# A change to a kernel

A Trainium2 kernel in Tile. Each change is traced through the code before it is run; then its result is given, and at the end why.

## The inputs

From the reference program:

~~~python
D_MODEL = 1024
BATCH = 1
SEQ = 256
DEPTH = 2
RMS_EPS = 1e-6
SSD_WIDTH = D_MODEL
SSD_HEAD_DIM = 64
SSD_HEADS = SSD_WIDTH // SSD_HEAD_DIM
SSD_GROUPS = 2
SSD_HEADS_PER_GROUP = SSD_HEADS // SSD_GROUPS
SSD_STATE = 64
SSD_CONV = 4
SSD_CHUNK = 128
SSD_CONV_DIM = SSD_WIDTH + 2 * SSD_GROUPS * SSD_STATE
GLA_HEADS = 8
GLA_VALUE_WIDTH = D_MODEL
GLA_KEY_WIDTH = D_MODEL // 2
GLA_HEAD_K = GLA_KEY_WIDTH // GLA_HEADS
GLA_HEAD_V = GLA_VALUE_WIDTH // GLA_HEADS
GLA_GATE_RANK = 16
GLA_GATE_NORMALIZER = 16.0
GLA_CHUNK = 64
EVEN_SPLITS = (SSD_WIDTH, SSD_CONV_DIM, SSD_HEADS, GLA_KEY_WIDTH, GLA_KEY_WIDTH, GLA_VALUE_WIDTH, GLA_GATE_RANK, GLA_VALUE_WIDTH)
EVEN_IN_WIDTH = sum(EVEN_SPLITS)
EVEN_MIX_WIDTH = SSD_WIDTH + GLA_VALUE_WIDTH
MOBA_HEADS = 16
MOBA_HEAD_DIM = 64
MOBA_WIDTH = MOBA_HEADS * MOBA_HEAD_DIM
MOBA_BLOCK = 256
MOBA_TOPK = 3
MOBA_Q_CHUNK = 32
ODD_IN_WIDTH = 4 * MOBA_WIDTH
N_EVEN = (DEPTH + 1) // 2
N_ODD = DEPTH // 2
def setup_inputs(seed: int = 0) -> dict:
    key = jax.random.key(seed)
    ks = jax.random.split(key, 20)
    nrm = jax.random.normal
    f32 = jnp.float32
    dt_init = jnp.exp(jax.random.uniform(ks[6], (N_EVEN, SSD_HEADS), f32, np.log(1e-3), np.log(1e-1)))
    return {
        'x': nrm(ks[0], (BATCH, SEQ, D_MODEL), f32),
        'even_norm': 1.0 + 0.02 * nrm(ks[1], (N_EVEN, D_MODEL), f32),
        'even_w_in': nrm(ks[2], (N_EVEN, D_MODEL, EVEN_IN_WIDTH), f32) * D_MODEL ** -0.5,
        'even_conv_w': nrm(ks[3], (N_EVEN, SSD_CONV, SSD_CONV_DIM), f32) * SSD_CONV ** -0.5,
        'even_conv_b': 0.02 * nrm(ks[4], (N_EVEN, SSD_CONV_DIM), f32),
        'even_a_log': jnp.log(jax.random.uniform(ks[5], (N_EVEN, SSD_HEADS), f32, 1.0, 16.0)),
        'even_dt_bias': dt_init + jnp.log(-jnp.expm1(-dt_init)),
        'even_d_skip': 1.0 + 0.1 * nrm(ks[7], (N_EVEN, SSD_HEADS), f32),
        'even_ssd_norm': 1.0 + 0.02 * nrm(ks[8], (N_EVEN, SSD_WIDTH), f32),
        'even_gate_w2': nrm(ks[9], (N_EVEN, GLA_GATE_RANK, GLA_KEY_WIDTH), f32) * GLA_GATE_RANK ** -0.5,
        'even_gate_b': 0.1 * nrm(ks[10], (N_EVEN, GLA_KEY_WIDTH), f32),
        'even_gla_norm': 1.0 + 0.02 * nrm(ks[11], (N_EVEN, GLA_HEAD_V), f32),
        'even_w_out': nrm(ks[12], (N_EVEN, EVEN_MIX_WIDTH, D_MODEL), f32) * EVEN_MIX_WIDTH ** -0.5,
        'odd_norm': 1.0 + 0.02 * nrm(ks[13], (N_ODD, D_MODEL), f32),
        'odd_w_in': nrm(ks[14], (N_ODD, D_MODEL, ODD_IN_WIDTH), f32) * D_MODEL ** -0.5,
        'odd_w_out': nrm(ks[15], (N_ODD, MOBA_WIDTH, D_MODEL), f32) * MOBA_WIDTH ** -0.5,
        'final_norm': 1.0 + 0.02 * nrm(ks[16], (D_MODEL,), f32),
    }
def setup_inputs(seed=0):
    import zlib
    import numpy as np
    out = dict(_drawn_inputs(seed))
    spreads = {}
    factors = {'even_conv_b': 4.038,
     'even_ssd_norm': 5.808,
     'even_gate_b': 3.917,
     'even_gla_norm': 7.981,
     'odd_norm': 8.0,
     'final_norm': 2.857}
    for name, (base, spread) in spreads.items():
        noise = np.random.default_rng([zlib.crc32(name.encode()), seed]).standard_normal(out[name].shape)
        drawn = base * np.exp(spread * noise) if base else spread * noise
        out[name] = jnp.asarray(drawn.astype(out[name].dtype))
    for name, factor in factors.items():
        out[name] = (out[name] * factor).astype(out[name].dtype)
    return out
~~~

## The kernel

This version passes the check below. Parts that the changes do not touch are left out, as marked.

~~~python
import heapq
import numpy as np
import concourse.bass as bass
import concourse.tile as tile
from concourse import mybir
from concourse._compat import with_exitstack
F32 = mybir.dt.float32
F32R = mybir.dt.float32r
AF = mybir.ActivationFunctionType
ALU = mybir.AluOpType
AX = mybir.AxisListType
P = 128
T = 256
D = 1024
KB = D // P
EPS = 1e-6
NEG = -1e30
NW = 7
NWARM = 20
CUTS_A0 = tuple((k, 1) for k in range(8))
AHEAD = 4
DL = {"ss": 1350, "rb": 5000, "gt": 1500, "ac": 7300, "act": 2600, "lg": 2150, "ln": 2250, "cb": 12400,
      "pair0": 11900, "pair1": 9700, "gla0": 650, "glagap": 3650, "gla1": 3350, "gla2": 8700, "r2": 10000,
      "turn": 4150, "rb1": 4000, "at0": 2600, "at2": 4350, "at3": 1800, "gqk": 250}
ORDER_A = (8, 9, "a1", 0, 10, 1, 11, 2, 14, 3, 13, 5, 12, 4, 15, 16, 6, "a3", 7, 17, "a2", "a4")
GLA_NEEDS = ("a3", "a3", "a4", "a4")
C_EN, C_SN, C_ON = 0, 8, 16
C_CW, C_CB, C_GB, C_DS, C_GN = 24, 64, 74, 78, 86
C_DTB, C_AL = 87, 103
C_N = 119
M_ID, M_TRI, M_MASK, M_SEL = 0, 128, 384, 768
M_N = 784
@with_exitstack
def trunk(ctx, tc, xT_d, x_d, cst_d, mat_d, gw2_d, fn_d, wa_d, wb_d, wc_d, wv_d, wp_d, wf_d, out_d):
    nc = tc.nc
    V, S, G, TE = nc.vector, nc.scalar, nc.gpsimd, nc.tensor
    cpool = ctx.enter_context(tc.tile_pool(name="consts", bufs=1))
    wraw = ctx.enter_context(tc.tile_pool(name="wraw", bufs=4))
    whi = ctx.enter_context(tc.tile_pool(name="whi", bufs=NW))
    wlo = ctx.enter_context(tc.tile_pool(name="wlo", bufs=NW))
    big = ctx.enter_context(tc.tile_pool(name="big", bufs=1))
    tmp = ctx.enter_context(tc.tile_pool(name="tmp", bufs=2))
    sm = ctx.enter_context(tc.tile_pool(name="sm", bufs=2))
    psg = ctx.enter_context(tc.tile_pool(name="psg", bufs=4, space=bass.MemoryType.PSUM))
    psm = ctx.enter_context(tc.tile_pool(name="psm", bufs=4, space=bass.MemoryType.PSUM))
    ctx.enter_context(tc.manual_schedule(engines={mybir.EngineType.PE}))
    def pg(name):
        return psg.tile([P, 512], F32, name=name, tag="g")
    def pm(name):
        return psm.tile([P, 512], F32, name=name, tag="m")
    def fetch(src, kbs, cols, name):
        raw = wraw.tile([P, kbs, cols], F32, name="r_" + name, tag="raw")
        nc.sync.dma_start(raw, src)
        return raw
    def split(raw, kbs, cols, name):
        hi = whi.tile([P, kbs, cols], F32R, name="h_" + name, tag="hi")
        lo = wlo.tile([P, kbs, cols], F32R, name="l_" + name, tag="lo")
        S.activation(hi, raw, AF.Copy)
        V.tensor_sub(lo, raw, hi.bitcast(F32))
        return hi, lo
    pieces, index, got, raws = [], {}, [], []
    def plan(key, src, kbs, cols):
        index[key] = len(pieces)
        pieces.append((key, src, kbs, cols))
    def prefetch(end):
        for j in range(len(got), min(len(pieces), end)):
            k_, src, kbs, cols = pieces[j]
            name = "_".join(str(q_) for q_ in k_)
            if j >= len(raws):
                raws.append(fetch(src, kbs, cols, name))
            got.append(split(raws[j], kbs, cols, name))
    def need(key, oldest=None):
        i = index[key]
        prefetch(max(i + 1, min(i + AHEAD, index[oldest or key] + NW)))
        return got[i]
    def plan_tm(name, src):
        for q_ in range(4):
            plan((name, q_), src[:, 2 * q_:2 * q_ + 2, :], 2, src.shape[2])
    for k0, n_ in CUTS_A0:
        plan(("a0", k0), wa_d[0][:, k0:k0 + n_, :], n_, 416)
    for j in ORDER_A:
        if isinstance(j, str):
            plan_tm(j, wa_d[int(j[1])])
        else:
            plan(("b", j), wb_d[j], KB, P)
    for j in range(18, 26):
        plan(("b", j), wb_d[j], KB, P)
    for n in range(2):
        plan_tm(f"c1{n}", wc_d[n, 1])
    for n in range(2):
        plan_tm(f"c0{n}", wc_d[n, 0])
    for n in range(2):
        plan_tm(f"v{n}", wv_d[n])
    for j in range(24):
        plan(("p", j), wp_d[j], KB, P)
    for n in range(2):
        plan_tm(f"f{n}", wf_d[n])
    clock = {"now": 0.0, "seq": 0}
    waiting = []
    def spend(ns):
        clock["now"] += ns
    def spawn(gen, delay=0.0):
        clock["seq"] += 1
        heapq.heappush(waiting, (clock["now"] + delay, clock["seq"], gen))
    def step():
        _, _, gen = heapq.heappop(waiting)
        try:
            spawn(gen, next(gen))
        except StopIteration:
            pass
    def due():
        while waiting and waiting[0][0] <= clock["now"]:
            step()
    def drain():
        while waiting:
            clock["now"] = max(clock["now"], waiting[0][0])
            step()
    def mm(out, lhsT, rhs, start=True, stop=True):
        m, n = lhsT.shape[-1], 1
        for d_ in rhs.shape[1:]:
            n *= d_
        TE.matmul(out, lhsT, rhs, start=start, stop=stop)
        spend(max(m / 1.2, n / 2.4) if lhsT.dtype == F32R else 2 * max(m / 1.2, n / 1.2))
    def tr(out, in_):
        TE.transpose(out, in_, ident)
        spend(107)
    def mm3(ps, ahi, alo, bhi, blo, first, last):
        mm(ps, ahi, bhi, first, False)
        mm(ps, ahi, blo, False, False)
        mm(ps, alo, bhi, False, last)
        due()
    warm = cpool.tile([P, T], F32R, name="warm")
    V.memset(warm.bitcast(F32), 0.0)
    wps = pm("warmp")
    for _ in range(NWARM):
        TE.matmul(wps[:, 0:T], warm[:, 0:P], warm, start=True, stop=True)
    xT = big.tile([P, KB, T], F32, name="xT", tag="xT")
    cst = cpool.tile([P, C_N], F32, name="cst")
    mat = cpool.tile([P, M_N], F32, name="mat")
    gw2 = cpool.tile([16, 512], F32, name="gw2")
    nc.scalar.dma_start(cst, cst_d)
    j = 0
    for k0, n_ in CUTS_A0:
        nc.sync.dma_start(xT[:, k0:k0 + n_, :], xT_d[:, k0:k0 + n_, :])
        for k_, src, kbs, cols in pieces[j:j + (1 if j < len(CUTS_A0) - 1 else 3)]:
            raws.append(fetch(src, kbs, cols, "_".join(str(q_) for q_ in k_)))
        j += 1
    nc.sync.dma_start(mat, mat_d)
    nc.sync.dma_start(gw2, gw2_d)
    ident = mat[:, M_ID:M_ID + P]
    tri = [mat[:, M_TRI + P * i:M_TRI + P * i + P] for i in range(2)]
    mask = mat[:, M_MASK:M_MASK + 3 * P]
    ones = cpool.tile([P, 1], F32, name="ones")
    mhalf = cpool.tile([P, 2], F32, name="mhalf")
    V.memset(ones, 1.0)
    V.memset(mhalf, -0.5)
    scanm = big.tile([P, 16, 64], F32, name="scanm", tag="s3")
    G.memset(scanm, 1.0)
    G.memset(scanm[:, :, 0:1], 0.0)
    hhi = big.tile([P, KB, T], F32R, name="hhi", tag="hhi")
    hlo = big.tile([P, KB, T], F32R, name="hlo", tag="hlo")
    xsq = big.tile([P, KB, T], F32, name="xsq", tag="y")
    kb = 0
    for i, n_ in enumerate(n_ for _, n_ in CUTS_A0):
        for kb in range(kb, kb + n_):
            en = cst[:, C_EN + kb:C_EN + kb + 1]
            if kb % 2:
                S.activation(hhi[:, kb, :], xT[:, kb, :], AF.Copy, scale=en)
            else:
                V.tensor_scalar(hhi[:, kb, :], xT[:, kb, :], en, None, op0=ALU.mult)
            V.scalar_tensor_tensor(hlo[:, kb, :], xT[:, kb, :], en, hhi[:, kb, :].bitcast(F32),
                                   op0=ALU.mult, op1=ALU.subtract)
        kb += 1
        prefetch(i + 1)
    for k4 in range(4):
        sq, src = xsq[:, 2 * k4:2 * k4 + 2, :], xT[:, 2 * k4:2 * k4 + 2, :]
        if k4 % 2:
            S.activation(sq, src, AF.Square)
        else:
            G.tensor_tensor(sq, src, src, op=ALU.mult)
    for a, b, n_ in ((0, 2, 2), (4, 6, 2), (0, 4, 2), (0, 1, 1)):
        G.tensor_tensor(xsq[:, a:a + n_, :], xsq[:, a:a + n_, :], xsq[:, b:b + n_, :], op=ALU.add)
    def rms_from_sum(ss, n, width, name):
        v = sm.tile([P, n], F32, name=name + "_v", tag=name + "_v")
        r = sm.tile([P, n], F32, name=name, tag=name)
        V.tensor_scalar(v, ss, 1.0 / width, EPS, op0=ALU.mult, op1=ALU.add)
        G.tensor_tensor(r, v, mhalf[:, 0:n], op=ALU.pow)
        return r
    def colsum(sq, name):
        ps = pm(name)
        for tt in range(2):
            mm(ps[:, tt:tt + 1], sq[:, tt * P:tt * P + P], ones)
        return ps
    def row_bcast(cols, name):
        ps = pm(name)
        for tt, c in enumerate(cols):
            tr(ps[:, tt * P:tt * P + P], c.to_broadcast([P, P]))
        return ps
    rb = cpool.tile([P, T], F32, name="rb")
    rhalf, rsq, rsv, rsh = (cpool.tile([P, 2], F32, name=n_) for n_ in ("rhalf", "rsq", "rsv", "rsh"))
    env = {}
    v = big.tile([P, 2, D], F32, name="v", tag="v")
    gs = big.tile([P, 2, D], F32, name="gs", tag="gs")
    dtr = sm.tile([P, 2, 16], F32, name="dtr", tag="dtr", bufs=1)
    glr = sm.tile([P, 2, 16], F32, name="glr", tag="glr", bufs=1)
    def tm_evac(c, tt, ps):
        r = env["rcol"][:, tt:tt + 1]
        lo, hi = c * 416 - 32, c * 416 + 416 - 32
        if c == 0:
            V.scalar_tensor_tensor(dtr[:, tt, :], ps[:, 0:16], r, cst[:, C_DTB:C_DTB + 16], op0=ALU.mult, op1=ALU.add)
            V.tensor_scalar(glr[:, tt, :], ps[:, 16:32], r, None, op0=ALU.mult)
        vlo, vhi = max(lo, 0), min(hi, D)
        if vhi > vlo:
            S.activation(v[:, tt, vlo:vhi], ps[:, vlo - lo:vhi - lo], AF.Copy, scale=rsq[:, tt:tt + 1])
        glo, ghi = max(lo - D, 0), hi - D
        if ghi > glo:
            n = ghi - glo
            th = tmp.tile([P, 416], F32, name=f"gth{c}_{tt}", tag="t2")
            src = ps[:, glo + D - lo:ghi + D - lo]
            S.activation(th[:, 0:n], src, AF.Tanh, scale=rhalf[:, tt:tt + 1])
            V.scalar_tensor_tensor(gs[:, tt, glo:ghi], th[:, 0:n], 1.0, src, op0=ALU.add, op1=ALU.mult)
    def gemm_tm(name, hi8, lo8, cols, outs, cuts=((0, 2), (2, 2), (4, 2), (6, 2))):
        for q_, (k0, n_) in enumerate(cuts):
            hi, lo = need((name, k0 if name == "a0" else q_))
            for tt in range(2):
                for j in range(n_):
                    kb = k0 + j
                    mm3(outs[tt][:, 0:cols], hi8[:, kb, tt * P:tt * P + P], lo8[:, kb, tt * P:tt * P + P],
                        hi[:, j, :], lo[:, j, :], kb == 0, kb == KB - 1)
    def gemm_a(c):
        ps = [pg(f"pa{c}_{tt}") for tt in range(2)]
        cuts = CUTS_A0 if c == 0 else ((0, 2), (2, 2), (4, 2), (6, 2))
        gemm_tm(f"a{c}", hhi, hlo, 416, ps, cuts)
        return ps
    def gemm_fm(key, hi8, lo8, name):
        hi, lo = need(key)
        ps = pg(name)
        for kb in range(KB):
            mm3(ps[:, 0:T], hi[:, kb, :], lo[:, kb, :], hi8[:, kb, :], lo8[:, kb, :], kb == 0, kb == KB - 1)
        return ps[:, 0:T]
    def gemm_b(blk):
        return gemm_fm(("b", blk), hhi, hlo, f"pb{blk}")
    def st(name):
        return sm.tile([P, 2, 16], F32, name=name, tag=name, bufs=1)
    na, se, sd, s1, s2, sp, mx, dt, dta = (st(n) for n in ("na", "se", "sd", "s1", "s2", "sp", "mx", "dt", "dta"))
    cwh = cpool.tile([P, 50], F32, name="cwh")
    ea = cpool.tile([P, 16], F32, name="ea")
    acs = st("acs")
    acT = cpool.tile([16, T], F32, name="acT")
    ahl = cpool.tile([P, T], F32R, name="ahl")
    sel = cpool.tile([P, 16], F32R, name="sel")
    G.memset(ahl.bitcast(F32), 0.0)
    glT = cpool.tile([16, T], F32, name="glT")
    gab = big.tile([P, 4, T], F32, name="gab", tag="s0")
    gmn = big.tile([P, 4, T], F32, name="gmn", tag="s1")
    gcs = big.tile([P, 16, 64], F32, name="gcs", tag="s2")
    flat = lambda a: a.rearrange("p a b -> p (a b)")
    def co_first(ps):
        env["rcol"] = rcol = rms_from_sum(colsum(xsq[:, 0, :], "ss1")[:, 0:2], 2, D, "rcol")
        V.tensor_scalar(rhalf, rcol, 0.5, None, op0=ALU.mult)
        V.tensor_tensor(rsq, rcol, rcol, op=ALU.mult)
        V.tensor_scalar(rsv, rsq, 1.0 / P, None, op0=ALU.mult)
        V.tensor_scalar(rsh, rsq, 0.5, None, op0=ALU.mult)
        V.tensor_scalar(cwh, cst[:, C_CW:C_CW + 50], 0.5, None, op0=ALU.mult)
        S.activation(ea, cst[:, C_AL:C_AL + 16], AF.Exp)
        for tt in range(2):
            tm_evac(0, tt, ps[tt])
        yield DL["rb"]
        S.activation(rb, row_bcast([rcol[:, tt:tt + 1] for tt in range(2)], "rbp")[:, 0:T], AF.Copy)
        env["rb"] = True
        V.scalar_tensor_tensor(na, dtr, -1.0, dtr, op0=ALU.mult, op1=ALU.min)
        S.activation(se, na, AF.Exp)
        V.tensor_scalar(sd, se, 2.0, None, op0=ALU.add)
        V.reciprocal(sd, sd)
        V.tensor_tensor(s1, se, sd, op=ALU.mult)
        V.tensor_tensor(s2, s1, s1, op=ALU.mult)
# ... lines 277 to 279 left out
        V.scalar_tensor_tensor(sp, sp, 1.0, s1, op0=ALU.add, op1=ALU.mult)
        V.tensor_scalar(mx, dtr, 0.0, None, op0=ALU.max)
        V.scalar_tensor_tensor(dt, sp, 2.0, mx, op0=ALU.mult, op1=ALU.add)
# ... lines 283 to 285 left out
        for tt in range(2):
# ... lines 287 to 290 left out
        for tt in range(2):
# ... lines 292 to 298 left out
        for tt in range(2):
# ... lines 300 to 312 left out
        S.activation(gab, gab, AF.Exp, scale=-1.0)
        S.activation(gab, gab, AF.Ln, bias=1.0)
        yield DL["ln"]
        V.tensor_sub(gmn, gmn, gab)
        V.tensor_tensor_scan(flat(gcs), flat(scanm), flat(gmn), 0.0, op0=ALU.mult, op1=ALU.add)
        env["gcs"] = True
    xs = big.tile([P, KB, T], F32, name="xs", tag="xT")
    bc = big.tile([P, 2, T], F32, name="bc", tag="bc")
    pads = []
    for i in range(2):
        pd = cpool.tile([P, T + 4], F32, name=f"pad{i}")
        G.memset(pd[:, 0:4], 0.0)
        pads.append(pd)
    def co_conv(blk, ps):
# ... lines 327 to 330 left out
        u = tmp.tile([P, T], F32, name=f"cu{blk}", tag="t1a")
# ... lines 332 to 335 left out
        th = tmp.tile([P, T], F32, name=f"cth{blk}", tag="t1b")
        S.activation(th, u, AF.Tanh)
        dst = xs[:, blk, :] if blk < 8 else bc[:, blk - 8, :]
        V.scalar_tensor_tensor(dst, th, 1.0, u, op0=ALU.add, op1=ALU.mult)
# ... lines 340 to 344 left out
    y = big.tile([P, KB, T], F32, name="y", tag="y")
    def co_cb():
        yield DL["cb"]
        for g in range(2):
            r = slice(64 * g, 64 * g + 64)
            ps = pm(f"cb{g}")
            mm(ps[:, 0:T], bc[r, 0, 0:P], bc[r, 1, :])
            mm(ps[:, T:T + P], bc[r, 0, P:T], bc[r, 1, P:T])
            sb = big.tile([P, 3 * P], F32, name=f"cbT{g}", tag=f"cbT{g}")
            S.activation(sb, ps[:, 0:3 * P], AF.Copy)
            cbT.append(sb)
    def co_pair(blk):
        yield DL["pair0"]
        tp = pm(f"xtp{blk}")
        for tt in range(2):
            tr(tp[:, tt * P:tt * P + P], xs[:, blk, tt * P:tt * P + P])
        xdt = tmp.tile([P, 2, 2, 64], F32, name=f"xdt{blk}", tag="t1c")
        V.tensor_tensor(xdt, tp[:, 0:T].rearrange("p (a b c) -> p a b c", a=2, b=2),
                        dt[:, :, 2 * blk:2 * blk + 2][:, :, :, None].to_broadcast([P, 2, 2, 64]), op=ALU.mult)
        e = tmp.tile([P, 2, 3, P], F32, name=f"e{blk}", tag="t3")
# ... lines 365 to 372 left out
        S.activation(ef, ef, AF.Exp, scale=-1.0)
# ... lines 374 to 380 left out
        rows = [slice(64 * j, 64 * j + 64) for j in range(2)]
# ... lines 382 to 387 left out
    q = big.tile([P, 4, T], F32, name="q", tag="obhi")
    k = big.tile([P, 4, T], F32, name="k", tag="oblo")
# ... lines 390 to 392 left out
    def co_gla_qk():
# ... lines 394 to 396 left out
        e1 = big.tile([P, 16, 64], F32, name="e1", tag="s0")
        e2 = big.tile([P, 16, 64], F32, name="e2", tag="s1")
        e3 = big.tile([P, 16, 64], F32, name="e3", tag="s3")
        e4 = big.tile([P, 16, 64], F32, name="e4", tag="s4")
        dl = cpool.tile([P, 4, 4], F32, name="dl")
        V.tensor_tensor(e2, gcs, gcs[:, :, 32:33].to_broadcast(full), op=ALU.subtract)
        V.tensor_tensor(e4, gcs[:, :, 63:64].to_broadcast(full), gcs, op=ALU.subtract)
        S.activation(e1, e2, AF.Exp, scale=1.0 / 16)
        S.activation(e2, e2, AF.Exp, scale=-1.0 / 16)
        S.activation(e3, gcs, AF.Exp, scale=1.0 / 16)
        S.activation(e4, e4, AF.Exp, scale=1.0 / 16)
        S.activation(dl.rearrange("p a b -> p (a b)"), gcs[:, :, 63], AF.Exp, scale=1.0 / 16)
        env["gla"] = (e1, e2, e3, e4, dl)
        V.scalar_tensor_tensor(e1, qf, 0.125, e1, op0=ALU.mult, op1=ALU.mult)
        V.scalar_tensor_tensor(e3, qf, 0.125, e3, op0=ALU.mult, op1=ALU.mult)
        V.tensor_tensor(e2, kf, e2, op=ALU.mult)
        V.tensor_tensor(e4, kf, e4, op=ALU.mult)
        qs = big.tile([P, 4, 2, 64], F32, name="qs", tag="qs")
        ks = big.tile([P, 4, 2, 64], F32, name="ks", tag="ks")
# ... lines 416 to 422 left out
        env["ob"] = tuple(big.tile([P, KB, T], F32R, name=n_, tag=n_) for n_ in ("obhi", "oblo"))
        env["gqk"] = True
    def co_gla_pair(b):
        e1, e2, e3, e4, dl = env["gla"]
        qs, ks = env["qs"], env["ks"]
        rows = [slice(64 * j, 64 * j + 64) for j in range(2)]
        heads = [2 * b, 2 * b + 1]
        sps = [pm(f"gs{h}") for h in heads]
        blkv = lambda a, r, c0, n: a[r, 4 * b + c0:4 * b + c0 + n, :].rearrange("p a b -> p (a b)")
        for sp_, r in zip(sps, rows):
            mm(sp_[:, 0:P], blkv(e2, r, 0, 2), blkv(e1, r, 0, 2))
        for sp_, r in zip(sps, rows):
            mm(sp_[:, P:2 * P], ks[r, b, :, :].rearrange("p a b -> p (a b)"),
               qs[r, b, :, :].rearrange("p a b -> p (a b)"))
        for sp_, r in zip(sps, rows):
# ... lines 438 to 442 left out
        for h, sp_ in zip(heads, sps):
            sT = tmp.tile([P, 3, P], F32, name=f"sT{h}", tag="t1d")
# ... lines 445 to 451 left out
        for h, sT in zip(heads, sTs):
# ... lines 453 to 457 left out
            sq = tmp.tile([P, T], F32, name=f"osq{h}", tag="t1e")
            ss = sm.tile([P, 2], F32, name=f"oss{h}", tag="oss")
# ... lines 460 to 462 left out
            rr = sm.tile([P, 2], F32, name=f"rr{h}", tag="rr")
# ... lines 464 to 467 left out
            ob = tmp.tile([P, T], F32, name=f"ob{h}", tag="t1f")
            for tt in range(2):
                V.scalar_tensor_tensor(ob[:, tt * P:tt * P + P], op[:, tt * P:tt * P + P], rr[:, tt:tt + 1],
                                       gs[:, tt, vc], op0=ALU.mult, op1=ALU.mult)
            obs.append(ob)
        yield DL["gla2"]
        obhi, oblo = env["ob"]
        gn = cst[:, C_GN:C_GN + 1]
        for h, ob in zip(heads, obs):
            tp = pm(f"obt{h}")
            for tt in range(2):
                tr(tp[:, tt * P:tt * P + P], ob[:, tt * P:tt * P + P])
            S.activation(obhi[:, h, :], tp[:, 0:T], AF.Copy, scale=gn)
            V.scalar_tensor_tensor(oblo[:, h, :], tp[:, 0:T], gn, obhi[:, h, :].bitcast(F32),
                                   op0=ALU.mult, op1=ALU.subtract)
    def co_gla():
        for b in range(4):
            while "gqk" not in env or any(f"a{c}" not in env for c in range(1, int(GLA_NEEDS[b][1]) + 1)):
                yield 200
            yield DL["gla0"] if b == 0 else DL["glagap"]
            spawn(co_gla_pair(b))
    ps = gemm_a(0)
    spawn(co_first(ps), DL["ss"])
    spawn(co_gla())
    due()
    for blk in ORDER_A:
        if isinstance(blk, str):
            ps = gemm_a(int(blk[1]))
            for tt in range(2):
                tm_evac(int(blk[1]), tt, ps[tt])
            env[blk] = True
            continue
        ps = gemm_b(blk)
        if blk < 10:
            spawn(co_conv(blk, ps))
            due()
        else:
            S.activation((q if blk < 14 else k)[:, (blk - 10) % 4, :], ps, AF.Copy)
            env["nqk"] = env.get("nqk", 0) + 1
            if env["nqk"] == 8:
                spawn(co_gla_qk())
    x1 = big.tile([P, 2, D], F32, name="x1", tag="xT")
    nc.scalar.dma_start(x1, x_d)
    ylate = {}
    acc = cpool.tile([P, T], F32, name="yacc")
    def gate_block(b, ps):
        u = tmp.tile([P, T], F32, name=f"zu{b}", tag="t1a")
        V.scalar_tensor_tensor(u, ps, 0.5, rb, op0=ALU.mult, op1=ALU.mult)
        th = tmp.tile([P, T], F32, name=f"zth{b}", tag="t1b")
        S.activation(th, u, AF.Tanh)
        V.scalar_tensor_tensor(th, th, 1.0, u, op0=ALU.add, op1=ALU.mult)
        V.tensor_tensor(y[:, b, :], y[:, b, :], th, op=ALU.mult)
        sq = tmp.tile([P, T], F32, name=f"ysq{b}", tag="t1g")
        S.activation(sq, y[:, b, :], AF.Square)
        if b == 0:
            G.tensor_copy(acc, sq)
        else:
            G.tensor_tensor(acc, acc, sq, op=ALU.add)
    for b in range(KB):
        gate_block(b, gemm_b(18 + b))
    drain()
    obhi, oblo = env["ob"]
    yhi = big.tile([P, KB, T], F32R, name="yhi", tag="v")
    ylo = big.tile([P, KB, T], F32R, name="ylo", tag="gs")
    for b in range(KB):
        sn = cst[:, C_SN + b:C_SN + b + 1]
        S.activation(yhi[:, b, :], y[:, b, :], AF.Copy, scale=sn)
        V.scalar_tensor_tensor(ylo[:, b, :], y[:, b, :], sn, yhi[:, b, :].bitcast(F32),
                               op0=ALU.mult, op1=ALU.subtract)
    def co_r2():
        yield DL["r2"]
        env["r2"] = rms_from_sum(colsum(acc, "ss2")[:, 0:2], 2, D, "r2")
    spawn(co_r2())
    for n in range(2):
        ps = [pg(f"pc1_{n}_{tt}") for tt in range(2)]
        gemm_tm(f"c1{n}", obhi, oblo, 512, ps)
        cs = slice(512 * n, 512 * n + 512)
        for tt in range(2):
            V.tensor_tensor(x1[:, tt, cs], x1[:, tt, cs], ps[tt], op=ALU.add)
    def part(ps, name, hi8, lo8, tt, kbs, oldest=None):
        for kb in kbs:
            hi, lo = need((name, kb // 2), oldest)
            mm3(ps, hi8[:, kb, tt * P:tt * P + P], lo8[:, kb, tt * P:tt * P + P], hi[:, kb % 2, :], lo[:, kb % 2, :],
                kb == 0, kb == KB - 1)
    def gemm_tt(name, hi8, lo8, tag):
        for tt in range(2):
            ps = pg(f"{tag}{tt}")
            part(ps, name, hi8, lo8, tt, range(KB), (name, 0) if tt == 0 else None)
            yield tt, ps
    ssn = sm.tile([P, 2, 2], F32, name="ssn", tag="ssn", bufs=1)
    h1hi = big.tile([P, KB, T], F32R, name="h1hi", tag="hhi")
    h1lo = big.tile([P, KB, T], F32R, name="h1lo", tag="hlo")
    def co_turn(tt, n):
        yield DL["turn"]
        tp = pm(f"htp{tt}{n}")
        for j in range(4):
            tr(tp[:, j * P:j * P + P], x1[:, tt, 512 * n + j * P:512 * n + j * P + P])
        for j in range(4):
            kb = 4 * n + j
            on = cst[:, C_ON + kb:C_ON + kb + 1]
            S.activation(h1hi[:, kb, tt * P:tt * P + P], tp[:, j * P:j * P + P], AF.Copy, scale=on)
            V.scalar_tensor_tensor(h1lo[:, kb, tt * P:tt * P + P], tp[:, j * P:j * P + P], on,
                                   h1hi[:, kb, tt * P:tt * P + P].bitcast(F32), op0=ALU.mult, op1=ALU.subtract)
    r1 = cpool.tile([P, 2], F32, name="r1")
    rq = cpool.tile([P, 2], F32, name="rq")
    rb1 = cpool.tile([P, T], F32, name="rb1")
    def co_norm():
        s = sm.tile([P, 2], F32, name="sn", tag="sn")
        V.tensor_tensor(s, ssn[:, :, 0], ssn[:, :, 1], op=ALU.add)
        V.tensor_scalar(s, s, 1.0 / D, EPS, op0=ALU.mult, op1=ALU.add)
        G.tensor_tensor(r1, s, mhalf, op=ALU.pow)
        V.tensor_scalar(rq, r1, -0.125, None, op0=ALU.mult)
        env["r1"] = True
        yield DL["rb1"]
        S.activation(rb1, row_bcast([r1[:, tt:tt + 1] for tt in range(2)], "rb1p")[:, 0:T], AF.Copy)
    for n in range(2):
        cs = slice(512 * n, 512 * n + 512)
        for tt, ps in gemm_tt(f"c0{n}", yhi, ylo, f"pc0{n}"):
            r2 = env["r2"]
            V.scalar_tensor_tensor(x1[:, tt, cs], ps, r2[:, tt:tt + 1], x1[:, tt, cs], op0=ALU.mult, op1=ALU.add)
            jk = tmp.tile([P, 512], F32, name=f"j{n}{tt}", tag="t2")
            S.activation(jk, x1[:, tt, cs], AF.Square, accum_out=ssn[:, tt, n:n + 1])
            spawn(co_turn(tt, n))
            due()
    spawn(co_norm())
    va = big.tile([P, 2, D], F32, name="va", tag="y")
    for n in range(2):
        for tt, ps in gemm_tt(f"v{n}", h1hi, h1lo, f"pv{n}"):
            S.activation(va[:, tt, 512 * n:512 * n + 512], ps, AF.Copy, scale=r1[:, tt:tt + 1])
            due()
    oghi = big.tile([P, KB, T], F32R, name="oghi", tag="obhi")
    oglo = big.tile([P, KB, T], F32R, name="oglo", tag="oblo")
    rows = [slice(64 * j, 64 * j + 64) for j in range(2)]
    halves = ((0, slice(0, P)), (1, slice(P, 3 * P)))
    def co_attn(pr, qt, kt, ops):
        yield DL["at0"]
        sps = [pm(f"as{pr}_{j}") for j in range(2)]
        for j, r in enumerate(rows):
            mm(sps[j][:, 0:P], qt[0][r, 0:P], kt[0][r, 0:P])
        for i, (a_, b_) in enumerate(((1, 1), (1, 2), (2, 1))):
            for j, r in enumerate(rows):
                mm(sps[j][:, P:3 * P], qt[a_][r, :], kt[b_][r, :], i == 0, i == 2)
        pts = [tmp.tile([P, 3 * P], F32, name=f"pt{pr}_{j}", tag="t1d") for j in range(2)]
        for j in range(2):
            pt = pts[j]
            nm = sm.tile([P, 2], F32, name=f"nm{pr}_{j}", tag="nm")
            sme = sm.tile([P, 2], F32, name=f"sme{pr}_{j}", tag="sme")
            for tt, cs in halves:
                V.tensor_tensor_reduce(out=pt[:, cs], in0=sps[j][:, cs], in1=mask[:, cs], scale=rq[:, tt:tt + 1],
                                       scalar=3e38, op0=ALU.add, op1=ALU.min, accum_out=nm[:, tt:tt + 1])
                S.activation(pt[:, cs], pt[:, cs], AF.Exp, scale=-1.0, bias=nm[:, tt:tt + 1],
                             accum_out=sme[:, tt:tt + 1])
            V.reciprocal(sme, sme)
            for tt, cs in halves:
                V.tensor_scalar(pt[:, cs], pt[:, cs], sme[:, tt:tt + 1], None, op0=ALU.mult)
        yield DL["at2"]
        pTs = []
        for j in range(2):
            tp = pm(f"ptp{pr}_{j}")
            for i in range(3):
                tr(tp[:, i * P:i * P + P], pts[j][:, i * P:i * P + P])
            pT = tmp.tile([P, 3 * P], F32, name=f"pT{pr}_{j}", tag="t3")
            S.activation(pT, tp[:, 0:3 * P], AF.Copy)
            pTs.append(pT)
        yield DL["at3"]
        hc = [slice(64 * (2 * pr + j), 64 * (2 * pr + j) + 64) for j in range(2)]
        for j, r in enumerate(rows):
            mm(ops[r, 0:T], va[:, 0, hc[j]], pTs[j][:, 0:T], True, False)
        for j, r in enumerate(rows):
            mm(ops[r, P:T], va[:, 1, hc[j]], pTs[j][:, T:3 * P], False, True)
        while ("z", pr) not in env:
            yield 300
        og = tmp.tile([P, T], F32, name=f"og{pr}", tag="t1f")
        V.tensor_tensor(og, ops[:, 0:T], env[("z", pr)], op=ALU.mult)
        S.activation(oghi[:, pr, :], og, AF.Copy)
        V.tensor_sub(oglo[:, pr, :], og, oghi[:, pr, :].bitcast(F32))
    for pr in range(8):
        qk = []
        for i in range(2):
            ps = gemm_fm(("p", 3 * pr + i), h1hi, h1lo, f"pp{pr}_{i}")
            t_ = tmp.tile([P, T], F32, name=f"qk{pr}_{i}", tag=("t1a", "t1c")[i])
            n_ = (P, T)[i]
            hi = big.tile([P, n_], F32R, name=f"qkh{pr}_{i}", tag=(("cbT0", "cbT1"), ("qs", "ks"))[i][pr % 2])
            lo = big.tile([P, n_], F32R, name=f"qkl{pr}_{i}", tag=(("s3", "s4"), ("bc", "gs"))[i][pr % 2])
            if i == 0:
                S.activation(t_[:, 0:P], ps[:, 0:P], AF.Copy)
                S.activation(hi, ps[:, P:T], AF.Copy)
                V.tensor_sub(lo, ps[:, P:T], hi.bitcast(F32))
            else:
                V.tensor_tensor(t_, ps, rb1, op=ALU.mult)
                S.activation(hi, t_, AF.Copy)
                V.tensor_sub(lo, t_, hi.bitcast(F32))
            qk.append((t_, hi, lo))
        ops = pm(f"ao{pr}")
        spawn(co_attn(pr, *qk, ops))
        ps = gemm_fm(("p", 3 * pr + 2), h1hi, h1lo, f"pp{pr}_2")
        th = tmp.tile([P, T], F32, name=f"mth{pr}", tag="t1b")
        zs = tmp.tile([P, T], F32, name=f"zs{pr}", tag="t1e")
        V.scalar_tensor_tensor(zs, ps, 0.5, rb1, op0=ALU.mult, op1=ALU.mult)
        S.activation(th, zs, AF.Tanh)
        V.scalar_tensor_tensor(zs, th, 1.0, zs, op0=ALU.add, op1=ALU.mult)
        env[("z", pr)] = zs
    fnb = big.tile([P, D], F32, name="fnb", tag="s2")
    nc.scalar.dma_start(fnb, fn_d.to_broadcast([P, D]))
    ssf = sm.tile([P, 2, 3], F32, name="ssf", tag="ssf", bufs=1)
    def add_res(c0, c1, tt, ps, i):
        cs = slice(c0, c1)
        V.tensor_tensor(x1[:, tt, cs], x1[:, tt, cs], ps, op=ALU.add)
        jk = tmp.tile([P, 512], F32, name=f"jf{c0}{tt}", tag="t2")
        S.activation(jk[:, 0:c1 - c0], x1[:, tt, cs], AF.Square, accum_out=ssf[:, tt, i:i + 1])
    def scale_w(c0, c1, tt):
        V.tensor_tensor(x1[:, tt, c0:c1], x1[:, tt, c0:c1], fnb[:, c0:c1], op=ALU.mult)
    def finish(tt, s, last):
        rv = sm.tile([P, 2], F32, name=f"rv{tt}", tag="rv")
        V.tensor_scalar(rv[:, 0:1], last, 1.0 / D, s, op0=ALU.mult, op1=ALU.add)
        G.tensor_tensor(rv[:, 1:2], rv[:, 0:1], mhalf[:, 0:1], op=ALU.pow)
        r = rv[:, 1:2]
        o = big.tile([P, D], F32, name=f"o{tt}", tag=f"s{tt}")
        S.activation(o[:, 0:512], x1[:, tt, 0:512], AF.Copy, scale=r)
        nc.scalar.dma_start(out_d[tt * P:tt * P + P, 0:512], o[:, 0:512])
        V.tensor_scalar(o[:, 512:D], x1[:, tt, 512:D], r, None, op0=ALU.mult)
        nc.sync.dma_start(out_d[tt * P:tt * P + P, 512:D], o[:, 512:D])
    pf = {(n, tt): pg(f"pf{n}_{tt}") for n in range(2) for tt in range(2)}
    lead = range(KB - 1)
    part(pf[0, 0], "f0", oghi, oglo, 0, lead, ("f0", 0))
    part(pf[0, 1], "f0", oghi, oglo, 1, lead)
    part(pf[1, 0], "f1", oghi, oglo, 0, lead, ("f0", 3))
    drain()
    sf = sm.tile([P, 2], F32, name="sf", tag="sf", bufs=1)
    for n in range(2):
        part(pf[n, 0], f"f{n}", oghi, oglo, 0, (KB - 1,), ("f0", 3))
        add_res(512 * n, 512 * n + 512, 0, pf[n, 0], n)
        scale_w(512 * n, 512 * n + 512, 0)
    V.tensor_scalar(sf[:, 0:1], ssf[:, 0, 0:1], 1.0 / D, EPS, op0=ALU.mult, op1=ALU.add)
    finish(0, sf[:, 0:1], ssf[:, 0, 1:2])
    part(pf[0, 1], "f0", oghi, oglo, 1, (KB - 1,), ("f0", 3))
    add_res(0, 512, 1, pf[0, 1], 0)
    scale_w(0, 512, 1)
    for i, ps in enumerate((pf[1, 1], pm("pflast"))):
        for kb in range(KB):
            hi, lo = need(("f1", kb // 2), ("f1", 0) if i == 0 else None)
            c = slice(256 * i, 256 * i + 256)
            mm3(ps[:, 0:256], oghi[:, kb, P:T], oglo[:, kb, P:T], hi[:, kb % 2, c], lo[:, kb % 2, c],
                kb == 0, kb == KB - 1)
        with tc.high_priority():
            add_res(512 + 256 * i, 768 + 256 * i, 1, ps[:, 0:256], 1 + i)
        scale_w(512 + 256 * i, 768 + 256 * i, 1)
        if i == 0:
            V.tensor_tensor(sf[:, 1:2], ssf[:, 1, 0:1], ssf[:, 1, 1:2], op=ALU.add)
            V.tensor_scalar(sf[:, 1:2], sf[:, 1:2], 1.0 / D, EPS, op0=ALU.mult, op1=ALU.add)
    finish(1, sf[:, 1:2], ssf[:, 1, 2:3])
def _pack(inp):
# ... lines 720 to 727 left out
    def tile_kc(w):
        m = w.reshape(-1, KB, P, 2, 512).transpose(3, 0, 2, 1, 4)
        return np.ascontiguousarray(m)
# ... lines 731 to 738 left out
    cst[:, C_GN] = a["even_gla_norm"][0]
    cst[:, C_DTB:C_DTB + 16] = a["even_dt_bias"][0][None, :]
    cst[:, C_AL:C_AL + 16] = a["even_a_log"][0][None, :]
    i = np.arange(P)
    mat = np.zeros((P, M_N), f)
    mat[:, M_ID:M_ID + P] = np.eye(P, dtype=f)
    mat[:, M_TRI:M_TRI + P] = -(i[:, None] > i[None, :]).astype(f)
    mat[:, M_TRI + P:M_TRI + 2 * P] = (i[:, None] <= i[None, :]).astype(f)
    low = np.where(i[None, :] <= i[:, None], 0.0, NEG).astype(f)
    mat[:, M_MASK:M_MASK + P] = low
    mat[:, M_MASK + 2 * P:M_MASK + 3 * P] = low
# ... lines 750 to 753 left out
    return {
# ... lines 755 to 757 left out
        "mat": mat,
        "gw2": np.ascontiguousarray(a["even_gate_w2"][0]),
        "fn": a["final_norm"].reshape(1, D),
        "wa": tile_cols(np.concatenate([dtw, gl, vw, gw], axis=1), 416),
# ... lines 762 to 767 left out
_ORDER = ["xT", "x", "cst", "mat", "gw2", "fn", "wa", "wb", "wc", "wv", "wp", "wf"]
def kernel(**inputs):
    import concourse.bacc as bacc
    from concourse.bass_utils import run_bass_kernel_spmd
    arrays = {"in_" + n: v for n, v in _pack(inputs).items()}
    nc = bacc.Bacc("TRN2", target_bir_lowering=False, num_devices=1)
    args = [nc.dram_tensor("in_" + n, arrays["in_" + n].shape, F32, kind="ExternalInput").ap() for n in _ORDER]
    args.append(nc.dram_tensor("out", (T, D), F32, kind="ExternalOutput").ap())
    with tile.TileContext(nc) as tc:
        trunk(tc, *args)
    r = run_bass_kernel_spmd(nc, [arrays], core_ids=[0])
    return r.results[0]["out"].reshape(1, T, D)
~~~

## The check

Each version is built for the chip and then run in the instruction-level simulator with its race detector on. The run must end, and the outputs must be finite and agree with the reference within bounds. A version can fail by a data race, a semaphore race, a deadlock, NaN or inf, wrong values, a read of memory that it has not written, or a refusal by the build. The simulator fills memory that was never written with NaN and refuses most reads of bytes that still belong to an earlier tile. Tile gives a tile its slot at its first write; tiles of one tag take their slots in the order in which the code first writes them, while other ready work may be reordered; a deadlock over slots is found when the kernel is built.

## Change 1, to the kernel above

~~~diff
--- before.py
+++ after.py
@@ -21,7 +21,7 @@
 AHEAD = 4
 DL = {"ss": 1350, "rb": 5000, "gt": 1500, "ac": 7300, "act": 2600, "lg": 2150, "ln": 2250, "cb": 12400,
       "pair0": 11900, "pair1": 9700, "gla0": 650, "glagap": 3650, "gla1": 3350, "gla2": 8700, "r2": 10000,
-      "turn": 4150, "rb1": 4000, "at0": 2600, "at2": 4350, "at3": 1800, "gqk": 250}
+      "turn": 4150, "rb1": 4000, "at0": 2600, "at2": 5000, "at1": 3700, "at3": 1800, "gqk": 250}
 ORDER_A = (8, 9, "a1", 0, 10, 1, 11, 2, 14, 3, 13, 5, 12, 4, 15, 16, 6, "a3", 7, 17, "a2", "a4")
 GLA_NEEDS = ("a3", "a3", "a4", "a4")
 C_EN, C_SN, C_ON = 0, 8, 16
@@ -91,8 +91,9 @@
         plan_tm(f"c0{n}", wc_d[n, 0])
     for n in range(2):
         plan_tm(f"v{n}", wv_d[n])
-    for j in range(24):
-        plan(("p", j), wp_d[j], KB, P)
+    for g in range(4):
+        for j in (0, 1, 3, 4, 2, 5):
+            plan(("p", 6 * g + j), wp_d[6 * g + j], KB, P)
     for n in range(2):
         plan_tm(f"f{n}", wf_d[n])
     clock = {"now": 0.0, "seq": 0}
@@ -129,7 +130,7 @@
         mm(ps, ahi, blo, False, False)
         mm(ps, alo, bhi, False, last)
         due()
-    warm = cpool.tile([P, T], F32R, name="warm")
+    warm = big.tile([P, T], F32R, name="warm", tag="s0")
     V.memset(warm.bitcast(F32), 0.0)
     wps = pm("warmp")
     for _ in range(NWARM):
@@ -137,7 +138,7 @@
     xT = big.tile([P, KB, T], F32, name="xT", tag="xT")
     cst = cpool.tile([P, C_N], F32, name="cst")
     mat = cpool.tile([P, M_N], F32, name="mat")
-    gw2 = cpool.tile([16, 512], F32, name="gw2")
+    gw2 = big.tile([16, 512], F32, name="gw2", tag="s4")
     nc.scalar.dma_start(cst, cst_d)
     j = 0
     for k0, n_ in CUTS_A0:
@@ -599,74 +600,86 @@
     oglo = big.tile([P, KB, T], F32R, name="oglo", tag="oblo")
     rows = [slice(64 * j, 64 * j + 64) for j in range(2)]
     halves = ((0, slice(0, P)), (1, slice(P, 3 * P)))
-    def co_attn(pr, qt, kt, ops):
+    def co_attn(g, qks):
+        prs = (2 * g, 2 * g + 1)
         yield DL["at0"]
-        sps = [pm(f"as{pr}_{j}") for j in range(2)]
-        for j, r in enumerate(rows):
-            mm(sps[j][:, 0:P], qt[0][r, 0:P], kt[0][r, 0:P])
-        for i, (a_, b_) in enumerate(((1, 1), (1, 2), (2, 1))):
+        sps = {}
+        for pr, (qt, kt) in zip(prs, qks):
             for j, r in enumerate(rows):
-                mm(sps[j][:, P:3 * P], qt[a_][r, :], kt[b_][r, :], i == 0, i == 2)
-        pts = [tmp.tile([P, 3 * P], F32, name=f"pt{pr}_{j}", tag="t1d") for j in range(2)]
-        for j in range(2):
-            pt = pts[j]
-            nm = sm.tile([P, 2], F32, name=f"nm{pr}_{j}", tag="nm")
-            sme = sm.tile([P, 2], F32, name=f"sme{pr}_{j}", tag="sme")
-            for tt, cs in halves:
-                V.tensor_tensor_reduce(out=pt[:, cs], in0=sps[j][:, cs], in1=mask[:, cs], scale=rq[:, tt:tt + 1],
-                                       scalar=3e38, op0=ALU.add, op1=ALU.min, accum_out=nm[:, tt:tt + 1])
-                S.activation(pt[:, cs], pt[:, cs], AF.Exp, scale=-1.0, bias=nm[:, tt:tt + 1],
-                             accum_out=sme[:, tt:tt + 1])
-            V.reciprocal(sme, sme)
-            for tt, cs in halves:
-                V.tensor_scalar(pt[:, cs], pt[:, cs], sme[:, tt:tt + 1], None, op0=ALU.mult)
+                sps[pr, j] = pm(f"as{pr}_{j}")
+                mm(sps[pr, j][:, 0:P], qt[0][r, 0:P], kt[0][r, 0:P])
+            for i, (a_, b_) in enumerate(((1, 1), (1, 2), (2, 1))):
+                for j, r in enumerate(rows):
+                    mm(sps[pr, j][:, P:3 * P], qt[a_][r, :], kt[b_][r, :], i == 0, i == 2)
+        ptb = big.tile([P, 4, 3 * P], F32, name=f"pt{g}", tag="v")
+        pts, pTs = {(pr, j): ptb[:, 2 * n + j, :] for n, pr in enumerate(prs) for j in range(2)}, {}
+        for pr in prs:
+            for j in range(2):
+                sp_ = sps[pr, j]
+                pt = pts[pr, j]
+                nm = sm.tile([P, 2], F32, name=f"nm{pr}_{j}", tag="nm")
+                sme = sm.tile([P, 2], F32, name=f"sme{pr}_{j}", tag="sme")
+                for tt, cs in halves:
+                    V.tensor_tensor_reduce(out=pt[:, cs], in0=sp_[:, cs], in1=mask[:, cs], scale=rq[:, tt:tt + 1],
+                                           scalar=3e38, op0=ALU.add, op1=ALU.min, accum_out=nm[:, tt:tt + 1])
+                    S.activation(pt[:, cs], pt[:, cs], AF.Exp, scale=-1.0, bias=nm[:, tt:tt + 1],
+                                 accum_out=sme[:, tt:tt + 1])
+                V.reciprocal(sme, sme)
+                for tt, cs in halves:
+                    V.tensor_scalar(pt[:, cs], pt[:, cs], sme[:, tt:tt + 1], None, op0=ALU.mult)
         yield DL["at2"]
-        pTs = []
-        for j in range(2):
-            tp = pm(f"ptp{pr}_{j}")
-            for i in range(3):
-                tr(tp[:, i * P:i * P + P], pts[j][:, i * P:i * P + P])
-            pT = tmp.tile([P, 3 * P], F32, name=f"pT{pr}_{j}", tag="t3")
-            S.activation(pT, tp[:, 0:3 * P], AF.Copy)
-            pTs.append(pT)
-        yield DL["at3"]
-        hc = [slice(64 * (2 * pr + j), 64 * (2 * pr + j) + 64) for j in range(2)]
-        for j, r in enumerate(rows):
-            mm(ops[r, 0:T], va[:, 0, hc[j]], pTs[j][:, 0:T], True, False)
-        for j, r in enumerate(rows):
-            mm(ops[r, P:T], va[:, 1, hc[j]], pTs[j][:, T:3 * P], False, True)
-        while ("z", pr) not in env:
+        for n, pr in enumerate(prs):
+            pTb = big.tile([P, 2, 3 * P], F32, name=f"pT{pr}", tag=f"s{n}")
+            for j in range(2):
+                tp = pm(f"ptp{pr}_{j}")
+                for i in range(3):
+                    tr(tp[:, i * P:i * P + P], pts[pr, j][:, i * P:i * P + P])
+                pTs[pr, j] = pTb[:, j, :]
+                S.activation(pTs[pr, j], tp[:, 0:3 * P], AF.Copy)
+            yield DL["at1"] if pr == prs[0] else DL["at3"]
+        ops = pm(f"ao{g}")
+        for n, pr in enumerate(prs):
+            hc = [slice(64 * (2 * pr + j), 64 * (2 * pr + j) + 64) for j in range(2)]
+            for j, r in enumerate(rows):
+                mm(ops[r, n * T:n * T + T], va[:, 0, hc[j]], pTs[pr, j][:, 0:T], True, False)
+            for j, r in enumerate(rows):
+                mm(ops[r, n * T + P:n * T + T], va[:, 1, hc[j]], pTs[pr, j][:, T:3 * P], False, True)
+        while ("z", prs[1]) not in env:
             yield 300
-        og = tmp.tile([P, T], F32, name=f"og{pr}", tag="t1f")
-        V.tensor_tensor(og, ops[:, 0:T], env[("z", pr)], op=ALU.mult)
-        S.activation(oghi[:, pr, :], og, AF.Copy)
-        V.tensor_sub(oglo[:, pr, :], og, oghi[:, pr, :].bitcast(F32))
-    for pr in range(8):
-        qk = []
-        for i in range(2):
-            ps = gemm_fm(("p", 3 * pr + i), h1hi, h1lo, f"pp{pr}_{i}")
-            t_ = tmp.tile([P, T], F32, name=f"qk{pr}_{i}", tag=("t1a", "t1c")[i])
-            n_ = (P, T)[i]
-            hi = big.tile([P, n_], F32R, name=f"qkh{pr}_{i}", tag=(("cbT0", "cbT1"), ("qs", "ks"))[i][pr % 2])
-            lo = big.tile([P, n_], F32R, name=f"qkl{pr}_{i}", tag=(("s3", "s4"), ("bc", "gs"))[i][pr % 2])
-            if i == 0:
-                S.activation(t_[:, 0:P], ps[:, 0:P], AF.Copy)
-                S.activation(hi, ps[:, P:T], AF.Copy)
-                V.tensor_sub(lo, ps[:, P:T], hi.bitcast(F32))
-            else:
-                V.tensor_tensor(t_, ps, rb1, op=ALU.mult)
-                S.activation(hi, t_, AF.Copy)
-                V.tensor_sub(lo, t_, hi.bitcast(F32))
-            qk.append((t_, hi, lo))
-        ops = pm(f"ao{pr}")
-        spawn(co_attn(pr, *qk, ops))
-        ps = gemm_fm(("p", 3 * pr + 2), h1hi, h1lo, f"pp{pr}_2")
-        th = tmp.tile([P, T], F32, name=f"mth{pr}", tag="t1b")
-        zs = tmp.tile([P, T], F32, name=f"zs{pr}", tag="t1e")
-        V.scalar_tensor_tensor(zs, ps, 0.5, rb1, op0=ALU.mult, op1=ALU.mult)
-        S.activation(th, zs, AF.Tanh)
-        V.scalar_tensor_tensor(zs, th, 1.0, zs, op0=ALU.add, op1=ALU.mult)
-        env[("z", pr)] = zs
+        for n, pr in enumerate(prs):
+            og = tmp.tile([P, T], F32, name=f"og{pr}", tag="t1f")
+            V.tensor_tensor(og, ops[:, n * T:n * T + T], env[("z", pr)], op=ALU.mult)
+            S.activation(oghi[:, pr, :], og, AF.Copy)
+            V.tensor_sub(oglo[:, pr, :], og, oghi[:, pr, :].bitcast(F32))
+    for g in range(4):
+        qks = []
+        for pr in (2 * g, 2 * g + 1):
+            qk = []
+            for i in range(2):
+                ps = gemm_fm(("p", 3 * pr + i), h1hi, h1lo, f"pp{pr}_{i}")
+                t_ = tmp.tile([P, T], F32, name=f"qk{pr}_{i}", tag=("t1a", "t1c")[i])
+                n_ = (P, T)[i]
+                hi = big.tile([P, n_], F32R, name=f"qkh{pr}_{i}", tag=(("cbT0", "cbT1"), ("qs", "ks"))[i][pr % 2])
+                lo = big.tile([P, n_], F32R, name=f"qkl{pr}_{i}", tag=(("s3", "s4"), ("bc", "gs"))[i][pr % 2])
+                if i == 0:
+                    S.activation(t_[:, 0:P], ps[:, 0:P], AF.Copy)
+                    S.activation(hi, ps[:, P:T], AF.Copy)
+                    V.tensor_sub(lo, ps[:, P:T], hi.bitcast(F32))
+                else:
+                    V.tensor_tensor(t_, ps, rb1, op=ALU.mult)
+                    S.activation(hi, t_, AF.Copy)
+                    V.tensor_sub(lo, t_, hi.bitcast(F32))
+                qk.append((t_, hi, lo))
+            qks.append(qk)
+        spawn(co_attn(g, qks))
+        for pr in (2 * g, 2 * g + 1):
+            ps = gemm_fm(("p", 3 * pr + 2), h1hi, h1lo, f"pp{pr}_2")
+            th = tmp.tile([P, T], F32, name=f"mth{pr}", tag="t1b")
+            zs = tmp.tile([P, T], F32, name=f"zs{pr}", tag=("t1e", "t1g")[pr % 2])
+            V.scalar_tensor_tensor(zs, ps, 0.5, rb1, op0=ALU.mult, op1=ALU.mult)
+            S.activation(th, zs, AF.Tanh)
+            V.scalar_tensor_tensor(zs, th, 1.0, zs, op0=ALU.add, op1=ALU.mult)
+            env[("z", pr)] = zs
     fnb = big.tile([P, D], F32, name="fnb", tag="s2")
     nc.scalar.dma_start(fnb, fn_d.to_broadcast([P, D]))
     ssf = sm.tile([P, 2, 3], F32, name="ssf", tag="ssf", bufs=1)
~~~

### Trace

1. Hunks in order.
- `DL`: `at2` 4350 → 5000, new `at1` 3700.
- Plan: `p` pieces ordered 0,1,3,4,2,5 per group of six.
- `warm` [128,256] f32r moves to `big` tag `s0`.
- `gw2` [16,512] moves to `big` tag `s4`.
- `co_attn(g, qks)`: two pairs; four `sps` tiles (tag `m`); `ptb` [128,4,384] on tag `v`; `pTb` [128,2,384] on `s0`/`s1`; one `ops` bank for both pairs; main loop regrouped; `zs` on `t1e`/`t1g`.

2. Plan order. For g=0 the loop needs p0,p1 (pr 0), p3,p4 (pr 1), then p2,p5. For g=3 it needs 18,19,21,22,20,23. Both equal the planned order, so `need` still walks the pieces one after another.

3. `warm` on `s0`. The memset writes it first and only the 20 warm-up matmuls read it. `gab`, next on `s0`, is written in `co_first`, after those matmuls on the PE. No cycle forms.

4. `gw2` on `s4`. The DMA writes it at the start. The next `s4` tile is `e4`, written from `gcs`. The reader of `gw2` is in lines left out of `co_first`; nothing is concluded from them.

5. Space. `ptb` is 4·384·4 = 6144 B, inside the 8192 B of `v`. `pTb` is 3072 B, inside the 4096 B of `s0`/`s1`. `gw2` is 2048 B and `warm` 1024 B, both inside existing tags. No tag grows. The matmul operands keep their dtypes, and each `ops` write is at most 256 columns in one bank.

6. Row tiles in the score matmuls. `rows[0]` and `rows[1]` write `sps[pr,0]` and `sps[pr,1]`, separate tiles and so separate banks. The `ops` writes differ in output partitions (0–63, 64–127), which are column tiles in different quadrants. The reads of `ops` come after all eight matmuls.

7. Does sharing `ops` break accumulation? Per row half j, PE order is: n=0 start on columns 0:256, n=0 accumulate on 128:256, n=1 start on 256:512, n=1 accumulate on 384:512. The Trainium skill, page "PSUM — Partial Sum Buffer", states that a first matmul clears the written-bits, not the data, of the bank on the quadrants it writes. The n=0 group is complete before n=1 starts, so its data stays. The n=1 start sets the bits on 256:512, and its second matmul adds. The same page states that matmuls start and complete in program order. The sums are right.

8. Trace clock. One f32r `mm` in `gemm_fm` spends max(128/1.2, 256/2.4) = 107; a `gemm_fm` is 24 of them, 2560. A group is six gemms, 15360, plus attention. Let S be the spawn time of `co_attn(g)`. The first step only yields 2600.
- Phase A (scores) at about S+2700, just inside the second z gemm. Per pair: two fp32 matmuls at 213 and six f32r at 107, 1067; both pairs 2133, ending near S+4800.
- The second z gemm ends near S+7250; the next group's q0 gemm runs to about S+9810.
- B1 (transposes n=0) is due near S+9800 and spends 642, ending near S+10500.
- B2 is due near S+14200, inside the next group's q1 gemm, ending near S+14900.
- C (PV and `og`) is due near S+16700; it spends 2·(2·427+2·213) = 2560.
- The next spawn is at S + 15360 + 2133 + 642 + 642 + 2560 ≈ S+21300 in steady state, counting C. Without C, k1 would end at 7250 + 4·2560 + 1284 ≈ S+18800, so C falls inside the k1 gemm, before the next spawn.
The phases of successive groups do not overlap.

9. `psm` slots (4). Phase A(g) takes all four. Are any still held? `ops(g-1)` is read by the `og` multiplies traced in C(g-1), before spawn g; `("z", prs[1])` was set long before, so no 300 loop runs. For g=0, `rb1p` and the `htp` tiles have readers traced during the `c0` and `v` gemms. The `tp` tiles in B1 need slots freed by the softmax reads of `sps`, traced in A. In C, `ops` follows four released `tp` tiles. The `sps[pr,1]` allocation waits on nothing later in PE order.

10. q/k tags, the riskiest lifetime. `t1a` has two slots and now holds `qk{2g}_0` and `qk{2g+1}_0` together; `t1c` likewise. `cbT0`, `cbT1`, `qs`, `ks`, `s3`, `s4`, `bc`, `gs` hold one tile each. All are read in A(g), at S+2700 to S+4800. The next writes follow the next q0 gemm, near S+9810. The PE readers are therefore ahead in PE order, and the evacuations get their slots.

11. `ptb` on `v`. The previous tile `yhi` is last read by the `c0` gemms. The two halves write columns 0:128 and 128:384 of each of the four rows, so all 384 columns are written before `tr` reads them. `ptb(g+1)` is written in A(g+1), after B2(g) read `ptb(g)`.

12. `pTb` on `s0`, `s1`. The earlier tiles `e1`, `e2` were last read before the first `drain()`. The copy fills `pTb[:, j, 0:384]`. `pTb(g+1)` is written in B1(g+1) and B2(g+1), after C(g).

13. `zs`. `zs{2g}` on `t1e` and `zs{2g+1}` on `t1g` are read in C(g), before the next group's z gemms, with two slots each. `nm` and `sme` have two slots, and each tile's readers precede the tile two later. `og` on `t1f` has two tiles per group.

14. Tail, g=3. The second z gemm ends near S+7250, then `part(pf[0,0], "f0", oghi, oglo, 0, lead, ...)` starts, with `lead = range(KB - 1)` = kb 0..6. Who has written `oghi[:, 6, :]` by then? In the kernel above pair 6 finished a pair earlier and only kb 7 was held back past `drain()`. Now pr 6 and pr 7 are both written in C(3). Each `mm3` in `part` has m=128, n=512: max(107, 213)·3 = 640. Reads of kb 0..6 run from S+7250; B1 intervenes near S+9800 with 642. The kb=6 matmuls are traced at about 7250 + 6·640 + 642 ≈ S+11730. C(3) is due near S+16700. So `mm3(ps, oghi[:, 6, 0:128], oglo[:, 6, 0:128], ...)` is traced about 5000 before the start of C(3), which traces `S.activation(oghi[:, pr, :], og, AF.Copy)` for pr=6. Tile sees read then write, and orders the write after the read. The margin is far above the error of step 8.

15. What those bytes hold. `oghi` took tag `obhi` at its first write in C(0), with kb 0..5 written by C(2). Block 6 was never written under the name `oghi`; the bytes are those of `obhi[:, 6, :]`, written in `co_gla_pair` at the same shape. `oglo` block 6 is likewise still `oblo`'s. The second part, `pf[0,1]`, reads kb=6 near S+16900, close to C(3); the first read is already enough.

16. Remaining tail. `o0`, `o1` on `s0`, `s1` are written in `finish`, after `drain()` has traced C(3). The four `pf` tiles fill `psg` as the last z tile is released by the `zs` write. No deadlock arises, since C(3) stands after the early read in PE order.

17. Weighing. Steps 2–13 and 16 close on printed lines; the build should find slots and space. Step 14 is certain on every schedule, because trace order fixes it. The simulator is expected to refuse the read of `oghi[:, 6, 0:128]`, bytes of the earlier tile `obhi`, in the first `part` of the tail, before wrong values could reach the output.

Verdict before the run: it reads memory that it has not written, or goes out of bounds (chance of passing: 3 in 100).

### Result

The version read memory that it had not written, or went out of bounds.

~~~text
RuntimeError: Attempt to read data for sbuf tensor oghi_2712 (id: 420) accessed memory that's potentially conflicting with
  - obhi_1404 (line 424, id: 213)
~~~

## Trying a fix

Steps 14 and 15 found it: the message's `oghi_2712` is read while its bytes still belong to `obhi_1404`, block 6 being unwritten under the new name. The repair must hold kb 6 back past `drain()` together with kb 7, for both `oghi` and `oglo`, in all three leading parts.

~~~diff
--- before.py
+++ after.py
@@ -702,5 +702,5 @@
         nc.sync.dma_start(out_d[tt * P:tt * P + P, 512:D], o[:, 512:D])
     pf = {(n, tt): pg(f"pf{n}_{tt}") for n in range(2) for tt in range(2)}
-    lead = range(KB - 1)
+    lead = range(KB - 2)
     part(pf[0, 0], "f0", oghi, oglo, 0, lead, ("f0", 0))
     part(pf[0, 1], "f0", oghi, oglo, 1, lead)
@@ -709,10 +709,10 @@
     sf = sm.tile([P, 2], F32, name="sf", tag="sf", bufs=1)
     for n in range(2):
-        part(pf[n, 0], f"f{n}", oghi, oglo, 0, (KB - 1,), ("f0", 3))
+        part(pf[n, 0], f"f{n}", oghi, oglo, 0, (KB - 2, KB - 1), ("f0", 3))
         add_res(512 * n, 512 * n + 512, 0, pf[n, 0], n)
         scale_w(512 * n, 512 * n + 512, 0)
     V.tensor_scalar(sf[:, 0:1], ssf[:, 0, 0:1], 1.0 / D, EPS, op0=ALU.mult, op1=ALU.add)
     finish(0, sf[:, 0:1], ssf[:, 0, 1:2])
-    part(pf[0, 1], "f0", oghi, oglo, 1, (KB - 1,), ("f0", 3))
+    part(pf[0, 1], "f0", oghi, oglo, 1, (KB - 2, KB - 1), ("f0", 3))
     add_res(0, 512, 1, pf[0, 1], 0)
     scale_w(0, 512, 1)
~~~

The leading parts read only kb 0 to 5, written by C(2) before the last spawn; `drain()` ensures that C(3) is traced before kb 6 and 7 are read. Each sum keeps its start at kb 0 and stop at kb 7. Both late blocks use piece 3, and `f0` 3 through `f1` 3 are five pieces within the seven slots. A fault later in the tail, hidden by the early stop, is the remaining risk, and it looks small. Chance of passing: 93 in 100.

The patched version passed the check.

The pass confirms that holding kb 6 behind `drain()` cures the fault in the simulator; the patched version was not run on a chip. "must hold kb 6 back ... in all three leading parts" is too strong. By the trace's clock the `pf[1, 0]` read of kb 6 already follows C(3), and the `pf[0, 1]` read is close to it. The shared `lead` gives up that early work. No run tested the hunks apart.

## Why change 1 failed

Tile orders conflicting accesses as the code issues them, so a read issued before its write does not wait for that write; the check's stated rule refuses most reads of bytes of an earlier tile. Before the change each `co_attn` wrote one block, so block 6 was likely traced in time and only block 7 was held back. A chip would be harmed too (not run): block 6 of the product would use old values.

The trace in hindsight. The forecast was right, by the real cause. Step 14 decided it, and step 15 named the pair of tiles that the message prints. Steps 4 and 12 touched partly left-out code: the reader of `gw2`, and the last readers of `e1` and `e2`. Step 17 therefore overstates when it says that steps 2 to 13 close on printed lines. Step 8 puts the phases about 500 to 800 too early: `due()` runs only after each `mm3`, so the first step of `co_attn` runs near S+320, the scores near S+3200 and C(3) near S+17500. By that count the `pf[0, 1]` read of kb 6 also comes just before C(3), and the `pf[1, 0]` read still comes after it; the finding of step 14 stands. The patched version differs from the failing one only in the tail, so the tag moves, the shared `ops` bank and the slot lifetimes of steps 3 to 13 pass in the simulator; their behaviour on a chip is not run.

To carry over. When a change groups deferred producers so that more blocks finish in the last coroutine, recount which blocks the consumer reads before `drain()`. A read of a block written in that last phase has to be traced after the write; placing it after `drain()` ensures this.
